# A change to a kernel

A Trainium2 kernel in raw Bass. Each change is traced through the code before it is run; then its result is given, and at the end why.

## The inputs

From the reference program:

~~~python
D_MODEL = 1024
BATCH = 1
SEQ = 256
DEPTH = 2
DEC_BATCH = 8
DEC_SEQ = 4
PAST_LEN = 2048
PAGE_SIZE = 128
D_A = D_MODEL // 2
D_B = D_MODEL // 2
CONV_A_WIDTH = 31
CONV_B_WIDTH = 3
POOL_WINDOWS = (2, 4, 8, 16)
N_POOL_GROUPS = len(POOL_WINDOWS)
POOL_GROUP = D_MODEL // N_POOL_GROUPS
POOL_HIST = max(POOL_WINDOWS) - 1
D_FF = 256 * ((8 * D_MODEL // 3 + 255) // 256)
N_EVEN = (DEPTH + 1) // 2
N_ODD = DEPTH // 2
EPS = 1e-6
kernel_name = "hybrid_conv_pool_macaron_decode_step"
_drawn_inputs = setup_inputs
def setup_inputs(seed: int = 0) -> dict:
    key = jax.random.key(seed)
    ks = jax.random.split(key, 24)
    f32 = jnp.float32
    nrm = lambda k, shape, s: jax.random.normal(k, shape, f32) * s
    return {
        "x_prompt": nrm(ks[0], (BATCH, SEQ, D_MODEL), 1.0),
        "x_sample": nrm(ks[1], (DEC_BATCH, DEC_SEQ, D_MODEL), 1.0),
        "state_conv_a": nrm(ks[2], (N_EVEN, DEC_BATCH, CONV_A_WIDTH - 1, D_A), 0.5),
        "state_conv_b": nrm(ks[3], (N_EVEN, DEC_BATCH, CONV_B_WIDTH - 1, D_B), 0.5),
        "state_pool": nrm(ks[4], (N_ODD, DEC_BATCH, POOL_HIST, D_MODEL), 1.0),
        "norm_g": 1.0 + nrm(ks[5], (DEPTH, 3, D_MODEL), 0.02),
        "ffn_w_in": nrm(ks[6], (DEPTH, 2, D_MODEL, 2 * D_FF), D_MODEL ** -0.5),
        "ffn_w_out": nrm(ks[7], (DEPTH, 2, D_FF, D_MODEL), D_FF ** -0.5),
        "mix_w_in": nrm(ks[8], (N_EVEN, D_MODEL, 2 * D_A + 3 * D_B), D_MODEL ** -0.5),
        "conv_a_w": nrm(ks[9], (N_EVEN, CONV_A_WIDTH, D_A), CONV_A_WIDTH ** -0.5),
        "conv_a_b": nrm(ks[10], (N_EVEN, D_A), 0.02),
        "ln_a_g": 1.0 + nrm(ks[11], (N_EVEN, D_A), 0.02),
        "ln_a_b": nrm(ks[12], (N_EVEN, D_A), 0.02),
        "conv_b_w": nrm(ks[13], (N_EVEN, CONV_B_WIDTH, D_B), CONV_B_WIDTH ** -0.5),
        "mix_w_out": nrm(ks[14], (N_EVEN, D_A + D_B, D_MODEL), (D_A + D_B) ** -0.5),
        "pool_w": nrm(ks[15], (N_ODD, N_POOL_GROUPS, POOL_GROUP, POOL_GROUP), POOL_GROUP ** -0.5),
        "pool_b": nrm(ks[16], (N_ODD, D_MODEL), 0.02),
        "pool_scale": 0.5 + nrm(ks[17], (N_ODD, D_MODEL), 0.05),
        "final_norm_g": 1.0 + nrm(ks[18], (D_MODEL,), 0.02),
    }
def setup_inputs(seed=0):
    import zlib
    import numpy as np
    out = dict(_drawn_inputs(seed))
    spreads = {}
    factors = {'conv_a_b': 3.808, 'ln_a_g': 6.301, 'ln_a_b': 8.0, 'pool_b': 7.922, 'final_norm_g': 2.905}
    for name, (base, spread) in spreads.items():
        noise = np.random.default_rng([zlib.crc32(name.encode()), seed]).standard_normal(out[name].shape)
        drawn = base * np.exp(spread * noise) if base else spread * noise
        out[name] = __import__('jax').numpy.asarray(drawn.astype(out[name].dtype))
    for name, factor in factors.items():
        out[name] = (out[name] * factor).astype(out[name].dtype)
    return out
~~~

## The kernel

This version passes the check below. Parts that the changes do not touch are left out, as marked.

~~~python
from contextlib import ExitStack
import concourse.bass as bass
from concourse import mybir
F32 = mybir.dt.float32
F32R = mybir.dt.float32r
ALU = mybir.AluOpType
ACT = mybir.ActivationFunctionType
P = 128
PROMPT, SEQS, STEP = 256, 8, 4
T = PROMPT + SEQS * STEP
D = 1024
KD = D // P
# ... lines 13 to 15 left out
KA = DA // P
TAPS_A, TAPS_B = 31, 3
HA, HB, HC = TAPS_A - 1, TAPS_B - 1, 15
WINDOWS = (2, 4, 8, 16)
EPS = 1e-6
RING, SLOT = 4, 2048
UNITS = KF // 2
IN_CHUNKS = 2 * UNITS
QUARTERS = 4
Q_SPLIT = ((0, 6), (6, 12), (12, 18), (18, 22))
OUT_CHUNKS = QUARTERS * len(Q_SPLIT)
FFN_CHUNKS = IN_CHUNKS + OUT_CHUNKS
A_UNITS = 10
A_CHUNKS = A_UNITS + 4
FFN_BASE = (0, FFN_CHUNKS + A_CHUNKS, 2 * FFN_CHUNKS + A_CHUNKS, 3 * FFN_CHUNKS + A_CHUNKS + 1)
# ... lines 31 to 43 stand in the diff
def sum_bank(n):
    return 3 if n > 0 else 5
def out_bank(m):
    return 4 + m % 4
def build(nc, a):
    ctx = ExitStack()
    with ctx:
        def sb(name, shape, dt=F32):
            return ctx.enter_context(nc.sbuf_tensor(name, shape, dt))
        def sem(name):
            return ctx.enter_context(nc.semaphore(name))
        w_raw = sb("w_raw", [P, RING, SLOT])
        w_hi = sb("w_hi", [P, RING, SLOT], F32R)
        w_lo = sb("w_lo", [P, RING, SLOT], F32R)
        x = sb("x", [P, KD, T])
        x_hi = sb("x_hi", [P, KD, T], F32R)
# ... lines 60 to 67 stand in the diff
        ones = sb("ones", [P, P])
        ident = sb("ident", [P, P])
        taps_hi = sb("taps_hi", [P, TAPS_A], F32R)
        taps_lo = sb("taps_lo", [P, TAPS_A])
        eps = sb("eps", [P, 1])
        primed = sb("primed", [P, 1])
        par = sb("par_sb", [P, PARAMS])
        bias_scaled = sb("bias_scaled", [P, KD])
        count_i = sb("count_i", [P, HC], mybir.dt.int32)
        inv_count = sb("inv_count", [P, len(WINDOWS), HC])
        head = sb("head", [P, 2, HC])
        mix = sb("mix", [P, 5760])
        psum = ctx.enter_context(nc.psum_tensor("psum", [P, 8, 512], F32))
# ... lines 81 to 86 left out
        y_b = mix[:, y0 + KA * T:y0 + 2 * KA * T].rearrange("p (i n) -> p i n", i=KA)
        ln_sq = y_b
        row_hi, row_lo = (h[:, 0:2, :].rearrange("p a b -> p (a b)")[:, 0:HA + PROMPT] for h in (h_hi, h_lo))
        diag_hi, diag_lo = (
            h[:, KD:KF, :].rearrange("p a b -> p (a b)")[:, 0:TAPS_A * P].rearrange("p (k n) -> p k n", k=TAPS_A)
            for h in (h_hi, h_lo))
# ... lines 93 to 103 stand in the diff
            s = ext[:, i, hist + PROMPT:hist + PROMPT + SEQS * (hist + STEP)]
# ... lines 105 to 112 stand in the diff
        w_high = sem("w_high")
        w_low = sem("w_low")
        w_used = sem("w_used")
# ... lines 116 to 121 left out
        hist_c_landed = sem("hist_c_landed")
# ... lines 123 to 125 left out
        x_new = sem("x_new")
        xg_ready = sem("xg_ready")
        x_high = sem("x_high")
        x_low = sem("x_low")
        squared = sem("squared")
        sum_step = sem("sum_step")
        stat_full = sem("stat_full")
        rms_ready = sem("rms_ready")
        r_ready = sem("r_ready")
# ... lines 135 to 152 left out
        conv_pe_ready = sem("conv_pe_ready")
        ident_zero = sem("ident_zero")
# ... lines 155 to 161 stand in the diff
        y_low = sem("y_low")
        ln_sum_full = sem("ln_sum_full")
        ln_centred = sem("ln_centred")
        ln_squared = sem("ln_squared")
        ln_var_full = sem("ln_var_full")
        ln_std_ready = sem("ln_std_ready")
# ... lines 168 to 179 stand in the diff
        own = sem("own")
        block = ctx.enter_context(nc.Block())
        def x_low_count(n, tiles):
            return KD * SPLIT_NORMS.index(n) + tiles
        def x_new_count(n, tiles):
            return KD * (n - 1) + tiles
        @block.sync
# ... lines 187 to 192 stand in the diff
            def load_in(f, c, half, unit):
                w = a["ffn_w_in"][f // 2, f % 2].rearrange("(k p) (g n) -> p k g n", p=P, g=2)
                dst = w_raw[:, c % RING, :].rearrange("p (k g n) -> p k g n", k=4, g=2)
                k = slice(4 * half, 4 * half + 4)
                cols = bass.ds(unit * 2 * P, 2 * P)
                load(c, dst[:, :, 0, :], w[:, k, 0, cols], dst[:, :, 1, :], w[:, k, 1, cols])
            def first_loads():
                w = a["ffn_w_in"][0, 0].rearrange("(k p) (g n) -> p k g n", p=P, g=2)
                dst = w_raw[:, 0, :].rearrange("p (k g n) -> p k g n", k=4, g=2)
                for half, landed in ((0, w_first), (1, w_landed[0])):
                    k = slice(2 * half, 2 * half + 2)
                    for g in range(2):
                        sp.dma_start(dst[:, k, g, :], w[:, k, g, 0:2 * P]).then_inc(landed, 16)
                    tiles = slice(4 * half, 4 * half + 4)
                    sp.dma_start(x[:, tiles, :], a["x_t"][:, tiles, :]).then_inc(x_landed[half], 16)
            def load_out(f, c, part, quarter):
# ... lines 209 to 211 left out
                dst = w_raw[:, c % RING, 0:(k1 - k0) * 2 * P].rearrange("p (k n) -> p k n", n=2 * P)
                cols = bass.ds(quarter * 2 * P, 2 * P)
                load(c, dst[:, 0:km - k0, :], w[:, k0:km, cols], dst[:, km - k0:k1 - k0, :], w[:, km:k1, cols])
            def ffn(f, small):
                base = FFN_BASE[f]
                if f == 0:
                    first_loads()
# ... lines 219 to 225 stand in the diff
                        slot_free(base + j, 4 * i)
                        load_in(f, base + j, j % 2, 2 * i + j // 2)
                for j in range(4 * (UNITS // 2), IN_CHUNKS):
                    slot_free(base + j)
                    load_in(f, base + j, j % 2, j // 2)
# ... lines 231 to 235 left out
            def mixer_a():
                w = a["mix_w_in"][0].rearrange("(k p) n -> p k n", p=P)
                for v in range(A_UNITS):
                    c = A_BASE + v
                    slot_free(c)
                    dst = w_raw[:, c % RING, :].rearrange("p (k g n) -> p k g n", k=KD, g=2)
# ... lines 242 to 244 left out
                    else:
                        c0 = 2 * DA + (v - 2 * KA) * 2 * P
                        dst = w_raw[:, c % RING, :].rearrange("p (k n) -> p k n", k=KD)
                        load(c, dst[:, 0:4, :], w[:, 0:4, c0:c0 + 2 * P], dst[:, 4:8, :], w[:, 4:8, c0:c0 + 2 * P])
                w = a["mix_w_out"][0].rearrange("(k p) n -> p k n", p=P)
                for o in range(4):
# ... lines 251 to 253 left out
                    dst = w_raw[:, c % RING, :].rearrange("p (k n) -> p k n", k=KA)
                    load(c, dst[:, 0:2, :], w[:, k0:k0 + 2, c0:c0 + 512],
                         dst[:, 2:4, :], w[:, k0 + 2:k0 + 4, c0:c0 + 512])
            def mixer_c():
                slot_free(C_BASE)
                w = a["pool_w"][0].rearrange("g (k p) n -> p (g k) n", p=P)
                dst = w_raw[:, C_BASE % RING, :].rearrange("p (k n) -> p k n", k=KD)
                load(C_BASE, dst[:, 0:4, :], w[:, 0:4, :], dst[:, 4:8, :], w[:, 4:8, :])
            def history_ab():
                for i in range(KA):
                    sp.dma_start(sample_of(ext_a, i, HA, 0, HA), a["hist_a"][:, i, :, :]).then_inc(hist_ab_landed, 16)
                    sp.dma_start(sample_of(ext_b, i, HB, 0, HB), a["hist_b"][:, i, :, :]).then_inc(hist_ab_landed, 16)
            def mixer_a_state():
                sp.wait_ge(a_evacuated, 2 * KA)
                sp.wait_ge(hist_ab_landed, 16 * 2 * KA)
                for i in range(KA):
                    sp.dma_start(a["new_a_prompt"][:, i, :], ext_a[:, i, PROMPT:PROMPT + HA]).then_inc(a_state_out, 16)
                    sp.dma_start(a["new_a_sample"][:, i, :, :], sample_of(ext_a, i, HA, STEP, HA)).then_inc(a_state_out, 16)
                    sp.dma_start(a["new_b_prompt"][:, i, :], ext_b[:, i, PROMPT:PROMPT + HB]).then_inc(a_state_out, 16)
                    sp.dma_start(a["new_b_sample"][:, i, :, :], sample_of(ext_b, i, HB, STEP, HB)).then_inc(a_state_out, 16)
# ... lines 274 to 293 stand in the diff
            sp.wait_ge(out_stored, 16 * KD // 2)
        @block.gpsimd
        def _(pool):
            pool.memset(ones[:, :], 1.0)
            pool.memset(eps[:, :], EPS).then_inc(consts_set, 1)
            pool.memset(ext_a[:, :, 0:HA], 0.0)
            pool.memset(ext_b[:, :, 0:HB], 0.0).then_inc(pads_set, 1)
            pool.iota(count_i[:, :], pattern=[[1, HC]], base=1, channel_multiplier=0).then_inc(count_set, 1)
            def low(c, n, more=0):
                pool.wait_ge(w_high, c + 1 + more)
# ... lines 304 to 310 left out
            def first(c):
                for k in range(4):
# ... lines 313 to 317 left out
                    pool.tensor_tensor(w_lo[:, c, cols], w_raw[:, c, cols], w_hi[:, c, cols].bitcast(F32),
                                       ALU.subtract).then_inc(first_low if k < 3 else w_low, 1)
            def ffn(f):
                base = FFN_BASE[f]
                for j in range(RING):
                    if f == 0 and j < 2:
# ... lines 324 to 329 stand in the diff
                for j in range(4 * (UNITS // 2), IN_CHUNKS):
                    low(base + j, SLOT)
                base += IN_CHUNKS
# ... lines 333 to 338 stand in the diff
                    pool.wait_ge(par_landed, 16)
                    pool.wait_ge(hist_ab_landed, 16 * 2 * KA)
                else:
                    pool.wait_ge(conv_sample_sum, i)
                row = sample_of(ext_a, i, HA, 0)
                under = bass.AP(row.tensor, row.offset, [[5760, P], [HA + STEP, SEQS], [1, STEP], [1, TAPS_A]])
                taps = par[:, PC_WA + TAPS_A * i:PC_WA + TAPS_A * (i + 1)]
                taps = taps.unsqueeze(1).unsqueeze(1).broadcast_to([P, SEQS, STEP, TAPS_A])
                pool.tensor_tensor(tap_prod, under, taps, ALU.mult).then_inc(tap_products, 1)
# ... lines 348 to 371 left out
        def _(act):
            def high(c, i=None):
                if c >= CHUNKS:
                    return
                more = 0 if i is None else i
                n = chunk_cols(c)
                act.wait_ge(w_landed[c % RING], 32 * (c // RING + 1) + 32 * more)
                if c >= RING:
                    act.wait_ge(w_used, c - RING + 1 + RING * more)
                act.activation(w_hi[:, c % RING, 0:n], w_raw[:, c % RING, 0:n], ACT.Copy).then_inc(w_high, 1)
            def norm_tile(n, m):
                if n == 0:
                    act.wait_ge(x_landed[m // 4], 16)
                else:
                    act.wait_ge(x_new, x_new_count(n, m + 1))
                if n in DIRECT_NORMS:
                    act.activation(x_hi[:, m, :], x[:, m, :], ACT.Copy,
                                   scale=pcol(PC_G + KD * n + m)).then_inc(x_high, 1)
                elif n in SPLIT_NORMS:
                    act.wait_ge(xg_ready, KD * (n - 1) + m + 1)
                    b = A_OUT_BANK[m] if n == 2 else out_bank(m)
# ... lines 393 to 401 stand in the diff
                if primes[0]:
                    act.wait_ge(prime_done, primes[0])
                primes[0] += 1
# ... lines 405 to 412 stand in the diff
                act.wait_ge(hid_ready, pairs_before + 1)
                act.activation(h_hi[:, j, :], bank(b), ACT.Copy).then_inc(hid_high, 1)
# ... lines 415 to 420 left out
            def ffn(f):
# ... lines 422 to 439 left out
                prime(ACT.Sqrt)
                for q in range(QUARTERS):
                    for j in range(3):
# ... lines 443 to 449 stand in the diff
                act.activation(h_hi[:, k, :], bank(b), ACT.Copy).then_inc(y_high, 1)
            def mixer_a():
                root(1)
                prime(ACT.Sigmoid)
                high(A_BASE + RING)
                for v in range(A_UNITS):
                    if v > 0:
                        high(A_BASE + RING + v)
                    if v < KA:
                        act.wait_ge(a_gate_scaled, v + 1)
                        act.activation(acted[:, v % 2, :], scaled[:, v % 2, :], ACT.Sigmoid).then_inc(a_gate_acted, 1)
# ... lines 461 to 474 left out
                    for k in range(DIAGS_AT_ONCE * v, min(DIAGS_AT_ONCE * (v + 1), TAPS_A)):
                        act.activation(diag_hi[:, k, :], ident[:, :], ACT.Copy, scale=taps_hi[:, k:k + 1].bitcast(F32))
                        act.activation(diag_lo[:, k, :], ident[:, :], ACT.Copy,
                                       scale=taps_lo[:, k:k + 1]).then_inc(diag_ready, 1)
                act.wait_ge(conv_pe_full, 1)
                act.activation(y_a[:, PE_TILE, 0:PROMPT], bank(4 + PE_TILE, 0, PROMPT), ACT.Identity,
                               bias=pcol(PC_BA + PE_TILE)).then_inc(conv_pe_ready, 1)
# ... lines 482 to 488 left out
                for i in range(KA):
# ... lines 490 to 492 left out
                    act.activation(bank(LN_BANK[i]), y_a[:, i, :], ACT.Silu, bias=pcol(PC_LB + i),
                                   scale=pcol(PC_LG + i)).then_inc(y_ready, 1)
# ... lines 495 to 499 left out
                for m in range(KA):
                    norm_tile(2, m)
                high(A_BASE + A_UNITS + 2 + RING)
                for m in range(KA, KD - 1):
                    norm_tile(2, m)
# ... lines 505 to 525 stand in the diff
            def first(c, k):
                act.wait_ge(w_first if (c, k) in ((0, 0), (0, 1)) else w_landed[c], 32)
                cols = slice(k * 4 * P, (k + 1) * 4 * P)
                act.activation(w_hi[:, c, cols], w_raw[:, c, cols], ACT.Copy).then_inc(first_high if k < 3 else w_high, 1)
# ... lines 530 to 550 left out
        def _(pe):
            def product(b, s, col, hi, lo, k, first, last):
                w_h, w_l = w_hi[:, s, col:col + P], w_lo[:, s, col:col + P]
                pe.matmul(bank(b), w_h, hi[:, k, :], start=first, stop=False)
                pe.matmul(bank(b), w_h, lo[:, k, :], start=False, stop=False)
# ... lines 556 to 561 stand in the diff
                for z in range(4):
                    g, pair = z % 2, z // 2
                    if z == 3 and before_last is not None:
                        before_last()
                    for k in range(4):
                        mm = product(banks + z, c % RING, (2 * k + g) * 2 * P + pair * P, x_hi, x_lo, 4 * half + k,
                                     half == 0 and k == 0, half == 1 and k == 3)
                    if half == 1 and z == 1:
                        mm.then_inc(pair_full, 1)
                mm.then_inc(w_used, 1)
            def first(c):
                for k in range(4):
                    if k < 3:
                        pe.wait_ge(first_low, 3 * c + k + 1)
                    else:
                        pe.wait_ge(w_low, c + 1)
                    pe.wait_ge(x_low, 4 * c + k + 1)
                    for z in range(4):
                        mm = product(z, c, (2 * k + z % 2) * 2 * P + z // 2 * P, x_hi, x_lo, 4 * c + k,
                                     c == 0 and k == 0, c == 1 and k == 3)
                        if c == 1 and k == 3 and z == 1:
                            mm.then_inc(pair_full, 1)
                mm.then_inc(w_used, 1)
            def ffn(f):
                base, n = FFN_BASE[f], FFN_NORM[f]
                if f == 0:
# ... lines 588 to 602 stand in the diff
                            pe.wait_ge(hid_low, 4 * i + (KF * f + j - 2))
                        unit_half(base + j, 4 * (j // 2 % 2), j % 2, 4 * i)
                pe.wait_ge(hid_low, KF * f + 2 * (UNITS - 2))
                unit_half(base + IN_CHUNKS - 2, 0, 0)
                unit_half(base + IN_CHUNKS - 1, 0, 1)
# ... lines 608 to 610 left out
                with pe.Fori(0, QUARTERS // 2) as i:
                    for q in range(2):
                        if nn in SPLIT_NORMS:
                            pe.wait_ge(x_low, 4 * i + x_low_count(nn, 2 * q - 2))
                        else:
                            pe.wait_ge(x_new, 4 * i + x_new_count(nn, 2 * q - 2))
                        for part, (k0, k1) in enumerate(Q_SPLIT):
# ... lines 618 to 621 left out
                            for z in range(2):
                                for k in range(k0, k1):
                                    mm = product(4 + 2 * q + z, c % RING, (k - k0) * 2 * P + z * P, h_hi, h_lo, k,
                                                 k == 0, k == KF - 1)
                            mm.then_inc(w_used, 1)
            def mixer_a():
                for v in range(A_UNITS):
                    c = A_BASE + v
                    banks = 2 * (v % 2)
# ... lines 631 to 661 left out
                for k in range(TAPS_A):
# ... lines 663 to 665 left out
                    mm = pe.matmul(out, diag_lo[:, k, :], row_hi[:, k:k + PROMPT], start=False, stop=k == TAPS_A - 1)
                mm.then_inc(conv_pe_full, 1)
                for i in range(KA):
# ... lines 669 to 673 left out
                    mm = pe.matmul(bank(4), ones[:, :], y_a[:, i, :], start=i == 0, stop=i == KA - 1)
# ... lines 675 to 678 left out
                for i in range(KA):
                    pe.wait_ge(ln_squared, i + 1)
                    mm = pe.matmul(bank(5), ones[:, :], ln_sq[:, i, :], start=i == 0, stop=i == KA - 1)
                mm.then_inc(ln_var_full, 1)
# ... lines 683 to 686 left out
                part(base + 2, range(KA, KD), KA, True)
# ... lines 688 to 704 stand in the diff
            ffn(2)
            mixer_c()
            ffn(3)
            stat(6)
        @block.vector
        def _(dve):
            steps = [0]
            def mark(ins):
                steps[0] += 1
                ins.then_inc(own, 1)
            def settle():
                dve.wait_ge(own, steps[0])
            def xg(n, m):
                b = A_OUT_BANK[m] if n == 2 else out_bank(m)
# ... lines 719 to 724 stand in the diff
                                             in1=x_hi[:, m, :].bitcast(F32), op0=ALU.mult,
                                             op1=ALU.subtract).then_inc(x_low, 1)
                elif n in SPLIT_NORMS:
# ... lines 728 to 739 stand in the diff
                dve.wait_ge(r_ready, n + 1)
            def hidden(f, p, i=0):
# ... lines 742 to 745 left out
                else:
                    dve.wait_ge(w_used, 4 * i + (FFN_BASE[f] + p + 1))
                dve.tensor_tensor(scaled[:, z, :], bank(b), r[:, :], ALU.mult).then_inc(gate_scaled, 1)
                dve.tensor_tensor(bank(b + 1), bank(b + 1), r[:, :], ALU.mult).then_inc(up_scaled, 1)
                dve.wait_ge(gate_acted, count)
                dve.wait_ge(up_scaled, count)
                dve.tensor_tensor(bank(b), bank(b + 1), acted[:, z, :], ALU.mult).then_inc(hid_ready, 1)
# ... lines 753 to 759 stand in the diff
                for p in range(4 * (UNITS // 2), KF):
                    hidden(f, p)
                n = NEXT_NORM[f]
                for q in range(QUARTERS):
                    dve.wait_ge(w_used, FFN_BASE[f] + IN_CHUNKS + 4 * (q + 1))
                    for m in (2 * q, 2 * q + 1):
                        dve.scalar_tensor_tensor(out=x[:, m, :], in0=bank(out_bank(m)), scalar=0.5, in1=x[:, m, :],
                                                 op0=ALU.mult, op1=ALU.add).then_inc(x_new, 1)
# ... lines 768 to 782 left out
            def tap_a(i, k):
                n = CONV_STEPS * i + k
                w = pcol(PC_WA + TAPS_A * i + k)
                src, acc = prompt_of(ext_a, i, HA, k), bank(4 + i, k % 2 * PROMPT, (k % 2 + 1) * PROMPT)
# ... lines 787 to 804 left out
            def conv_b(v):
# ... lines 806 to 815 left out
                for k in range(TAPS_B):
                    settle()
                    w = pcol(PC_WB + TAPS_B * i + k)
                    for src, acc, res in (
# ... lines 820 to 824 left out
                        else:
                            ins = dve.scalar_tensor_tensor(out=res if k == TAPS_B - 1 else acc, in0=src, scalar=w,
# ... lines 827 to 830 left out
            def gate_b(v):
# ... lines 832 to 838 left out
                for t in range(2):
                    b, i = 2 * (v % 2) + t, 2 * (v - 2 * KA) + t
                    dve.wait_ge(y_high, i + 1)
                    ins = dve.tensor_tensor(h_lo[:, KA + i, :], bank(b), h_hi[:, KA + i, :].bitcast(F32), ALU.subtract)
                    ins.then_inc(y_low, 1)
            def mixer_a():
# ... lines 845 to 873 left out
                for i in range(KA):
                    dve.wait_ge(y_high, KA + i + 1)
                    dve.tensor_tensor(h_lo[:, i, :], bank(LN_BANK[i]), h_hi[:, i, :].bitcast(F32),
                                      ALU.subtract).then_inc(y_low, 1)
                def add_out(m):
                    if m % 4 == 3:
                        dve.wait_ge(w_used, A_BASE + A_UNITS + m // 4 * 2 + 2)
                    else:
                        dve.wait_ge(a_out_full, 3 * (m // 4) + m % 4 + 1)
                    dve.tensor_tensor(x[:, m, :], bank(A_OUT_BANK[m]), x[:, m, :], ALU.add).then_inc(x_new, 1)
                    xg(2, m)
                for m in range(KD):
                    add_out(m)
                    if m > 0:
# ... lines 888 to 894 stand in the diff
                settle()
                for g in (3, 2, 1, 0):
                    mark(dve.tensor_scalar(inv_count[:, g, :], inv_count[:, 0, :], float(WINDOWS[g]), None, ALU.min))
# ... lines 898 to 966 stand in the diff
            dve.wait_ge(par_landed, 16)
            for m in range(KD):
                close_tile(0, m)
# ... lines 970 to 977 left out
PE_TILE = KA - 1
# ... lines 979 to 1035 left out
~~~

## The check

Each version is built for the chip and then run in the instruction-level simulator with its race detector on. The run must end, and the outputs must be finite and agree with the reference within bounds. A version can fail by a data race, a semaphore race, a deadlock, NaN or inf, wrong values, a read of memory that it has not written, or a refusal by the build. The simulator fills memory that was never written with NaN and refuses most reads of bytes that still belong to an earlier tile.

## Change 1, to the kernel above

~~~diff
--- before.py
+++ after.py
@@ -31,13 +31,15 @@
 A_BASE = FFN_CHUNKS
 C_BASE = 3 * FFN_CHUNKS + A_CHUNKS
 CHUNKS = C_BASE + 1 + FFN_CHUNKS
-SPLIT_NORMS = (0, 1, 2, 3, 5)
+SPLIT_NORMS = (0, 1, 2, 3, 4, 5)
 DIRECT_NORMS = (0, 5)
 FFN_NORM = (0, 2, 3, 5)
 NEXT_NORM = (1, 3, 4, 6)
+FIRST_IN = 3 * (((0, 0), (1, 0), (0, 1), (1, 1)),) + (((0, 0), (0, 1), (1, 0), (1, 1)),)
 SUM_STEPS = KD - 1
 STAT_BANK, R_BANK = 4, 2
 A_OUT_BANK = (3, 0, 1, 2, 4, 5, 6, 7)
+C_BANK = (0, 1, 2, 3, 5, 6, 7, 4)
 LN_BANK = (4, 5, 7, 4)
 PC_G, PC_WA, PC_BA, PC_LG, PC_LB, PC_WB, PC_PB, PC_PS = 0, 56, 180, 184, 188, 192, 204, 212
 PARAMS = 220
@@ -60,8 +62,8 @@
         x_lo = sb("x_lo", [P, KD, T], F32R)
         h_hi = sb("h_hi", [P, KF, T], F32R)
         h_lo = sb("h_lo", [P, KF, T], F32R)
-        scaled = sb("scaled", [P, 2, T])
-        acted = sb("acted", [P, 2, T])
+        gate_buf = sb("gate_buf", [P, 4, T])
+        scaled, acted = gate_buf[:, 0:2, :], gate_buf[:, 2:4, :]
         norm_buf = sb("norm_buf", [P, 4, T])
         squares, rms, square_sum = norm_buf[:, 0:2, :], norm_buf[:, 2, :], norm_buf[:, 3, :]
         r = sb("r", [P, T])
@@ -93,11 +95,21 @@
         n_prod = SEQS * STEP * TAPS_A
         tap_prod = norm_buf[:, :, :].rearrange("p a b -> p (a b)")[:, 0:n_prod].rearrange(
             "p (s t k) -> p s t k", s=SEQS, t=STEP)
+        n_hist = SEQS * HC
+        n_tail = HC + SEQS * STEP
         ec_w = HC + PROMPT + SEQS * (HC + STEP)
-        ext_c = mix[:, 0:KD * ec_w].rearrange("p (i n) -> p i n", i=KD)
-        win = [mix[:, (KD + 2 * z) * ec_w:(KD + 2 * z + 2) * ec_w].rearrange("p (i n) -> p i n", i=2)
-               for z in range(2)]
-        y_out = mix[:, 0:KD * T].rearrange("p (i n) -> p i n", i=KD)
+        taken = [0]
+        def of_mix(tiles, n):
+            taken[0] += tiles * n
+            return mix[:, taken[0] - tiles * n:taken[0]].rearrange("p (i n) -> p i n", i=tiles)
+        state_c = of_mix(KD, SEQS * (HC + STEP)).rearrange("p i (s n) -> p (i s) n", s=SEQS)
+        prompt_tail = of_mix(KD, HC)
+        xg_tail = of_mix(KD, n_tail)
+        y_out = mix[:, taken[0]:taken[0] + KD * T].rearrange("p (i n) -> p i n", i=KD)
+        ext_c = of_mix(KD, ec_w)
+        c_squares = of_mix(2, T)
+        win = [buf[:, :, :].rearrange("p a b -> p (a b)")[:, 0:2 * ec_w].rearrange("p (i n) -> p i n", i=2)
+               for buf in (gate_buf, norm_buf)]
         def prompt_of(ext, i, hist, at, n=PROMPT):
             return ext[:, i, at:at + n]
         def sample_of(ext, i, hist, at, n=STEP):
@@ -105,8 +117,13 @@
             return s.rearrange("p (s n) -> p s n", s=SEQS)[:, :, at:at + n]
         def bank(b, lo=0, hi=T):
             return psum[:, b, lo:hi]
+        def square_total(n):
+            return square_sum if n == 5 else bank(sum_bank(n))
+        def squares_of(n):
+            return c_squares if n == 5 else squares
         def sample_cols(ap):
             return ap.rearrange("p (s n) -> p s n", s=SEQS)
+        late_stat = psum[:, STAT_BANK:STAT_BANK + 2, T:T + T // 2]
         def pcol(c):
             return par[:, c:c + 1]
         w_landed = [sem(f"w_landed{i}") for i in range(RING)]
@@ -155,7 +172,6 @@
         ident_set = sem("ident_set")
         conv_sample_sum = sem("conv_sample_sum")
         conv_sample = sem("conv_sample")
-        x_biased = sem("x_biased")
         prime_done = sem("prime_done")
         y_ready = sem("y_ready")
         y_high = sem("y_high")
@@ -168,12 +184,11 @@
         ln_scaled = sem("ln_scaled")
         a_out_full = sem("a_out_full")
         a_state_out = sem("a_state_out")
-        c_h_ready = sem("c_h_ready")
-        window_step = sem("window_step")
-        pooled_ready = sem("pooled_ready")
-        pooled_high = sem("pooled_high")
-        pooled_low = sem("pooled_low")
-        c_out_full = sem("c_out_full")
+        c_full = sem("c_full")
+        c_hist_ready = sem("c_hist_ready")
+        c_evacuated = sem("c_evacuated")
+        tail_ready = sem("tail_ready")
+        state_ready = sem("state_ready")
         c_state_out = sem("c_state_out")
         y_done = sem("y_done")
         out_stored = sem("out_stored")
@@ -187,6 +202,8 @@
         def _(sp):
             def slot_free(c, more=0):
                 sp.wait_ge(w_low, c - RING + 1 + more)
+                if c == C_BASE + RING:
+                    sp.wait_ge(w_used, C_BASE + 1)
             def load(c, dst0, src0, dst1, src1):
                 sp.dma_start(dst0, src0).then_inc(w_landed[c % RING], 16)
                 sp.dma_start(dst1, src1).then_inc(w_landed[c % RING], 16)
@@ -219,7 +236,7 @@
                 for j in range(1 if f == 0 else 0, RING):
                     if f > 0:
                         slot_free(base + j)
-                    load_in(f, base + j, j % 2, j // 2)
+                    load_in(f, base + j, *FIRST_IN[f][j])
                 small()
                 with sp.Fori(0, UNITS // 2 - 1) as i:
                     for j in range(RING, 2 * RING):
@@ -274,20 +291,19 @@
             def history_c():
                 sp.wait_ge(a_state_out, 16 * 4 * KA)
                 sp.wait_ge(y_low, KD)
-                for m in range(KD):
-                    sp.dma_start(sample_of(ext_c, m, HC, 0, HC), a["hist_c"][:, m, :, :]).then_inc(hist_c_landed, 16)
+                sp.dma_start(state_c[:, :, 0:HC], a["hist_c"].rearrange("p i s n -> p (i s) n")).then_inc(hist_c_landed, 16)
             def mixer_c_state():
-                sp.wait_ge(c_h_ready, KD)
-                for m in range(KD):
-                    sp.dma_start(a["new_c_prompt"][:, m, :], ext_c[:, m, PROMPT:PROMPT + HC]).then_inc(c_state_out, 16)
-                    sp.dma_start(a["new_c_sample"][:, m, :, :], sample_of(ext_c, m, HC, STEP, HC)).then_inc(c_state_out, 16)
+                sp.wait_ge(state_ready, 2)
+                sp.dma_start(a["new_c_prompt"], prompt_tail).then_inc(c_state_out, 16)
+                sp.dma_start(a["new_c_sample"].rearrange("p i s n -> p (i s) n"),
+                             state_c[:, :, STEP:HC + STEP]).then_inc(c_state_out, 16)
             ffn(0, history_ab)
             mixer_a()
             ffn(1, mixer_a_state)
             ffn(2, history_c)
             mixer_c()
             ffn(3, mixer_c_state)
-            sp.wait_ge(c_state_out, 16 * 2 * KD)
+            sp.wait_ge(c_state_out, 32)
             for m in range(0, KD, 2):
                 sp.wait_ge(y_done, m + 2)
                 sp.dma_start(a["y_t"][:, m:m + 2, :], y_out[:, m:m + 2, :]).then_inc(out_stored, 16)
@@ -324,6 +340,8 @@
                         first(j)
                     else:
                         low(base + j, SLOT)
+                    if f == 3 and j == 2:
+                        new_state_c()
                 with pool.Fori(0, UNITS // 2 - 1) as i:
                     for j in range(RING, 2 * RING):
                         low(base + j, SLOT, 4 * i)
@@ -333,6 +351,16 @@
                 with pool.Fori(0, QUARTERS) as q:
                     for j in range(RING):
                         low(base + j, (Q_SPLIT[j][1] - Q_SPLIT[j][0]) * 2 * P, 4 * q)
+            def new_state_c():
+                pool.wait_ge(tail_ready, KD)
+                pool.wait_ge(r_ready, 5)
+                pool.wait_ge(hist_c_landed, 16)
+                tail_r = r[:, PROMPT - HC:PROMPT].unsqueeze(1).broadcast_to([P, KD, HC])
+                pool.tensor_tensor(prompt_tail, xg_tail[:, :, 0:HC], tail_r, ALU.mult).then_inc(state_ready, 1)
+                sample_r = sample_cols(r[:, PROMPT:T]).unsqueeze(1).broadcast_to([P, KD, SEQS, STEP])
+                pool.tensor_tensor(state_c[:, :, HC:HC + STEP].rearrange("p (i s) n -> p i s n", s=SEQS),
+                                   xg_tail[:, :, HC:n_tail].rearrange("p i (s n) -> p i s n", s=SEQS),
+                                   sample_r, ALU.mult).then_inc(state_ready, 1)
             def tap_product(i):
                 pool.wait_ge(a_evacuated, i + 1)
                 if i == 0:
@@ -393,9 +421,12 @@
                     act.activation(x_hi[:, m, :], bank(b), ACT.Copy).then_inc(x_high, 1)
                 if m == 0 and n == 2:
                     act.wait_ge(x_low, x_low_count(n, 1))
+                if n == 4:
+                    act.activation(xg_tail[:, m, :], x[:, m, PROMPT - HC:T], ACT.Copy,
+                                   scale=pcol(PC_G + KD * n + m)).then_inc(tail_ready, 1)
                 if m >= 3:
                     act.wait_ge(sum_step, SUM_STEPS * n + m - 2)
-                dst = bank(sum_bank(n)) if m == 0 else squares[:, m % 2, :]
+                dst = square_total(n) if m == 0 else squares_of(n)[:, m % 2, :]
                 act.activation(dst, x[:, m, :], ACT.Square).then_inc(squared, 1)
             primes = [0]
             def prime(func):
@@ -405,8 +436,10 @@
                 act.activation(primed[:, :], eps[:, :], func).then_inc(prime_done, 1)
             def root(n):
                 act.wait_ge(stat_full, n + 1)
-                act.activation(rms, bank(STAT_BANK), ACT.Sqrt, bias=eps[:, :],
-                               scale=1.0 / D).then_inc(rms_ready, 1)
+                dst, src = rms, bank(STAT_BANK)
+                if n == 5:
+                    dst, src = rms.rearrange("p (z n) -> p z n", z=2), late_stat
+                act.activation(dst, src, ACT.Sqrt, bias=eps[:, :], scale=1.0 / D).then_inc(rms_ready, 1)
             def hidden(f, b, z, j, pairs_before):
                 act.wait_ge(gate_scaled, pairs_before + 1)
                 act.activation(acted[:, z, :], scaled[:, z, :], ACT.Silu).then_inc(gate_acted, 1)
@@ -443,7 +476,7 @@
                         high(base + 4 * q + j + RING)
                     for m in (2 * q, 2 * q + 1):
                         norm_tile(NEXT_NORM[f], m)
-                    if q == QUARTERS - 1 and NEXT_NORM[f] not in SPLIT_NORMS:
+                    if q == QUARTERS - 1 and NEXT_NORM[f] in (4, 6):
                         root(NEXT_NORM[f])
                     high(base + 4 * q + 3 + RING)
             def split_y(k, b):
@@ -505,21 +538,17 @@
                 norm_tile(2, KD - 1)
                 high(A_BASE + A_UNITS + 3 + RING)
             def mixer_c():
-                for g in range(4):
-                    tiles = (2 * g, 2 * g + 1)
-                    for m in tiles:
-                        act.wait_ge(c_h_ready, m + 1)
-                        act.activation(x[:, m, :], x[:, m, :], ACT.Identity,
-                                       bias=bias_scaled[:, m:m + 1]).then_inc(x_biased, 1)
-                    if g > 1:
-                        norm_tile(5, 2 * g - 4)
-                        norm_tile(5, 2 * g - 3)
-                    for m in tiles:
-                        act.wait_ge(pooled_ready, m + 1)
-                        act.activation(h_hi[:, m, :], bank(m % 2), ACT.Copy).then_inc(pooled_high, 1)
-                for m in range(KD - 4, KD):
+                for m in range(KD):
+                    if m < 6:
+                        act.wait_ge(c_full, m // 2 + 1)
+                    else:
+                        act.wait_ge(w_used, C_BASE + 1)
+                    act.activation(sample_of(ext_c, m, HC, 0, HC),
+                                   bank(C_BANK[m], T, T + n_hist).rearrange("p (s n) -> p s n", s=SEQS),
+                                   ACT.Copy, scale=pcol(PC_PS + m)).then_inc(c_hist_ready, 1)
+                high(C_BASE + RING)
+                for m in range(KD):
                     norm_tile(5, m)
-                high(C_BASE + RING)
             act.dma_start(par[:, :], a["par"]).then_inc(par_landed, 16)
             act.wait_ge(consts_set, 1)
             prime(ACT.Sqrt)
@@ -556,6 +585,12 @@
                 return pe.matmul(bank(b), w_l, hi[:, k, :], start=False, stop=last)
             def stat(n):
                 pe.wait_ge(sum_step, SUM_STEPS * (n + 1))
+                if n == 5:
+                    for z in range(2):
+                        mm = pe.matmul(late_stat[:, z, :], ones[:, :], square_sum[:, z * T // 2:(z + 1) * T // 2],
+                                       start=True, stop=True)
+                    mm.then_inc(stat_full, 1)
+                    return
                 pe.matmul(bank(STAT_BANK), ones[:, :], square_sum, start=True, stop=True).then_inc(stat_full, 1)
             def unit_half(c, banks, half, more=0, before_last=None):
                 pe.wait_ge(w_low, c + 1 + more)
@@ -588,15 +623,24 @@
                     first(0)
                     stat(n)
                     first(1)
+                elif f == 3:
+                    pe.wait_ge(x_low, x_low_count(n, 4))
+                    unit_half(base, 0, 0)
+                    pe.wait_ge(c_evacuated, KD)
+                    unit_half(base + 1, 4, 0)
+                    pe.wait_ge(x_low, x_low_count(n, KD))
+                    unit_half(base + 2, 0, 1, before_last=lambda: stat(n))
+                    unit_half(base + 3, 4, 1)
                 else:
                     pe.wait_ge(x_low, x_low_count(n, 4))
                     unit_half(base, 0, 0, before_last=lambda: pe.wait_ge(sum_step, SUM_STEPS * (n + 1)))
                     pe.wait_ge(x_low, x_low_count(n, KD))
                     stat(n)
                     unit_half(base + 1, 0, 1)
-                pe.wait_ge(r_ready, n + 1)
-                unit_half(base + 2, 4, 0)
-                unit_half(base + 3, 4, 1)
+                if f < 3:
+                    pe.wait_ge(r_ready, n + 1)
+                    unit_half(base + 2, 4, 0)
+                    unit_half(base + 3, 4, 1)
                 with pe.Fori(0, UNITS // 2 - 1) as i:
                     for j in range(4, 8):
                         if j % 2 == 0:
@@ -688,17 +732,24 @@
                 pe.wait_ge(w_low, base + 4)
                 part(base + 3, range(KA, KD), 0, False)
             def mixer_c():
-                stat(4)
                 pe.wait_ge(w_low, C_BASE + 1)
+                pe.wait_ge(hist_c_landed, 16)
                 for g in range(4):
-                    pe.wait_ge(pooled_low, 2 * g + 2)
-                    if g >= 2:
-                        pe.wait_ge(x_low, x_low_count(5, 2 * g - 2))
+                    if g == 1:
+                        stat(4)
+                    if g == 3:
+                        pe.wait_ge(rms_ready, 5)
+                    pe.wait_ge(x_low, x_low_count(4, (2, 4, 8, 8)[g]))
                     for z in range(2):
+                        b, s = C_BANK[2 * g + z], C_BASE % RING
                         for k in range(2):
-                            mm = product(out_bank(2 * g + z), C_BASE % RING, (2 * g + k) * 2 * P + z * P, h_hi, h_lo,
-                                         2 * g + k, k == 0, k == 1)
-                    mm.then_inc(c_out_full if g < 3 else w_used, 1)
+                            i, col = 2 * g + k, (2 * g + k) * 2 * P + z * P
+                            product(b, s, col, x_hi, x_lo, i, k == 0, k == 1)
+                        for k in range(2):
+                            i, col = 2 * g + k, (2 * g + k) * 2 * P + z * P
+                            mm = pe.matmul(bank(b, T, T + n_hist), w_raw[:, s, col:col + P],
+                                           state_c[:, SEQS * i:SEQS * (i + 1), 0:HC], start=k == 0, stop=k == 1)
+                    mm.then_inc(c_full if g < 3 else w_used, 1)
             ffn(0)
             mixer_a()
             ffn(1)
@@ -719,6 +770,9 @@
                 dve.wait_ge(x_new, x_new_count(n, m + 1))
                 dve.tensor_scalar(bank(b), x[:, m, :], pcol(PC_G + KD * n + m), None, ALU.mult).then_inc(xg_ready, 1)
             def close_tile(n, m):
+                low_part(n, m)
+                add_squares(n, m)
+            def low_part(n, m):
                 if n in DIRECT_NORMS:
                     dve.wait_ge(x_high, x_low_count(n, m + 1))
                     dve.scalar_tensor_tensor(out=x_lo[:, m, :], in0=x[:, m, :], scalar=pcol(PC_G + KD * n + m),
@@ -728,12 +782,13 @@
                     b = A_OUT_BANK[m] if n == 2 else out_bank(m)
                     dve.wait_ge(x_high, x_low_count(n, m + 1))
                     dve.tensor_tensor(x_lo[:, m, :], bank(b), x_hi[:, m, :].bitcast(F32), ALU.subtract).then_inc(x_low, 1)
+            def add_squares(n, m):
                 if m > 0:
                     dve.wait_ge(squared, KD * n + m + 1)
                     if m > 1:
                         dve.wait_ge(sum_step, SUM_STEPS * n + m - 1)
-                    dst = square_sum if m == KD - 1 else bank(sum_bank(n))
-                    dve.tensor_tensor(dst, bank(sum_bank(n)), squares[:, m % 2, :], ALU.add).then_inc(sum_step, 1)
+                    dst = square_sum if m == KD - 1 else square_total(n)
+                    dve.tensor_tensor(dst, square_total(n), squares_of(n)[:, m % 2, :], ALU.add).then_inc(sum_step, 1)
             def inverse(n, dst):
                 dve.wait_ge(rms_ready, n + 1)
                 dve.reciprocal(dst, rms).then_inc(r_ready, 1)
@@ -753,7 +808,11 @@
                 dve.wait_ge(hid_high, count)
                 dve.tensor_tensor(h_lo[:, j, :], bank(b), h_hi[:, j, :].bitcast(F32), ALU.subtract).then_inc(hid_low, 1)
             def ffn(f):
+                if f == 3:
+                    dve.wait_ge(state_ready, 2)
                 inverse(FFN_NORM[f], r[:, :])
+                if f == 3:
+                    dve.wait_ge(w_used, FFN_BASE[f] + 3)
                 with dve.Fori(0, UNITS // 2) as i:
                     for p in range(4):
                         hidden(f, p, i)
@@ -888,7 +947,6 @@
                         close_tile(2, m - 1)
                 close_tile(2, KD - 1)
             def mixer_c():
-                dve.wait_ge(a_state_out, 16 * 4 * KA)
                 mark(dve.memset(ext_c[:, :, 0:HC], 0.0))
                 dve.wait_ge(count_set, 1)
                 mark(dve.tensor_copy(inv_count[:, 0, :], count_i[:, :]))
@@ -898,69 +956,66 @@
                 settle()
                 mark(dve.reciprocal(inv_count[:, :, :], inv_count[:, :, :]))
                 mark(dve.tensor_tensor(bias_scaled[:, :], par[:, PC_PB:PC_PB + KD], par[:, PC_PS:PC_PS + KD], ALU.mult))
-                inverse(4, bank(R_BANK))
-                dve.wait_ge(hist_c_landed, 16 * KD)
+                inverse(4, r[:, :])
                 settle()
-                def normalised(m):
-                    g = pcol(PC_G + KD * 4 + m)
-                    mark(dve.scalar_tensor_tensor(out=prompt_of(ext_c, m, HC, HC), in0=x[:, m, 0:PROMPT], scalar=g,
-                                                  in1=bank(R_BANK, 0, PROMPT), op0=ALU.mult, op1=ALU.mult))
-                    dve.scalar_tensor_tensor(out=sample_of(ext_c, m, HC, HC), in0=sample_cols(x[:, m, PROMPT:T]),
-                                             scalar=g, in1=sample_cols(bank(R_BANK, PROMPT, T)), op0=ALU.mult,
-                                             op1=ALU.mult).then_inc(c_h_ready, 1)
-                def pooled_rest(g):
-                    for m in (2 * g, 2 * g + 1):
-                        dve.wait_ge(pooled_high, m + 1)
-                        dve.tensor_tensor(h_lo[:, m, :], bank(m % 2), h_hi[:, m, :].bitcast(F32),
-                                          ALU.subtract).then_inc(pooled_low, 1)
-                def residual(g):
-                    if g < 3:
-                        dve.wait_ge(c_out_full, g + 1)
-                    else:
-                        dve.wait_ge(w_used, C_BASE + 1)
-                    for m in (2 * g, 2 * g + 1):
-                        dve.wait_ge(x_biased, m + 1)
-                        dve.scalar_tensor_tensor(out=x[:, m, :], in0=bank(out_bank(m)), scalar=pcol(PC_PS + m),
-                                                 in1=x[:, m, :], op0=ALU.mult, op1=ALU.add).then_inc(x_new, 1)
-                    close_tile(5, 2 * g)
-                    close_tile(5, 2 * g + 1)
+                def scaled_out(m):
+                    b, ps = C_BANK[m], pcol(PC_PS + m)
+                    if m % 2 == 0:
+                        if m < 6:
+                            dve.wait_ge(c_full, m // 2 + 1)
+                        else:
+                            dve.wait_ge(w_used, C_BASE + 1)
+                    mark(dve.scalar_tensor_tensor(out=prompt_of(ext_c, m, HC, HC), in0=bank(b, 0, PROMPT), scalar=ps,
+                                                  in1=r[:, 0:PROMPT], op0=ALU.mult, op1=ALU.mult))
+                    dve.scalar_tensor_tensor(out=sample_of(ext_c, m, HC, HC), in0=sample_cols(bank(b, PROMPT, T)),
+                                             scalar=ps, in1=sample_cols(r[:, PROMPT:T]), op0=ALU.mult,
+                                             op1=ALU.mult).then_inc(c_evacuated, 1)
+                def less_own(m):
+                    bias = bias_scaled[:, m:m + 1]
+                    mark(dve.scalar_tensor_tensor(out=x[:, m, 0:PROMPT], in0=x[:, m, 0:PROMPT], scalar=bias,
+                                                  in1=prompt_of(ext_c, m, HC, HC), op0=ALU.add, op1=ALU.subtract))
+                    mark(dve.scalar_tensor_tensor(out=sample_cols(x[:, m, PROMPT:T]), in0=sample_cols(x[:, m, PROMPT:T]),
+                                                  scalar=bias, in1=sample_of(ext_c, m, HC, HC), op0=ALU.add,
+                                                  op1=ALU.subtract))
                 for g, w in enumerate(WINDOWS):
+                    tiles = (2 * g, 2 * g + 1)
+                    for m in tiles:
+                        scaled_out(m)
+                    if g > 0:
+                        for m in tiles:
+                            close_tile(5, m - 2)
+                    dve.wait_ge(c_evacuated, 2 * g + 2)
+                    dve.wait_ge(c_hist_ready, 2 * g + 2)
+                    settle()
                     src, tile, n, z = ext_c, slice(2 * g, 2 * g + 2), 1, 0
-                    normalised(2 * g)
-                    normalised(2 * g + 1)
-                    dve.wait_ge(c_h_ready, 2 * g + 2)
-                    settle()
-                    if g > 0:
-                        dve.wait_ge(pooled_ready, 2 * g)
                     while n < w:
                         first = 2 * n - 1
                         mark(dve.tensor_tensor(win[z][:, :, first:ec_w], src[:, tile, first:ec_w],
                                                src[:, tile, first - n:ec_w - n], ALU.add))
+                        if n == 1:
+                            for m in tiles:
+                                less_own(m)
                         settle()
                         src, tile, n, z = win[z], slice(0, 2), 2 * n, 1 - z
-                    mark(dve.tensor_tensor(head[:, 0, :], src[:, 0, HC:2 * HC], inv_count[:, g, :], ALU.mult))
-                    mark(dve.tensor_tensor(head[:, 1, :], src[:, 1, HC:2 * HC], inv_count[:, g, :], ALU.mult))
-                    if g > 0:
-                        pooled_rest(g - 1)
-                        dve.wait_ge(pooled_low, 2 * g)
-                    if g > 1:
-                        residual(g - 2)
-                    settle()
-                    for m in (2 * g, 2 * g + 1):
-                        b = m % 2
-                        mark(dve.tensor_tensor(bank(b, 0, HC), head[:, b, :], ext_c[:, m, HC:2 * HC], ALU.subtract))
-                        mark(dve.scalar_tensor_tensor(out=bank(b, HC, PROMPT), in0=src[:, b, 2 * HC:HC + PROMPT],
-                                                      scalar=1.0 / w, in1=ext_c[:, m, 2 * HC:HC + PROMPT],
-                                                      op0=ALU.mult, op1=ALU.subtract))
-                        dve.scalar_tensor_tensor(out=sample_cols(bank(b, PROMPT, T)), in0=sample_of(src, b, HC, HC),
-                                                 scalar=1.0 / w, in1=sample_of(ext_c, m, HC, HC),
-                                                 op0=ALU.mult, op1=ALU.subtract).then_inc(pooled_ready, 1)
-                pooled_rest(3)
-                residual(2)
-                residual(3)
+                    for t in range(2):
+                        mark(dve.tensor_tensor(head[:, t, :], src[:, t, HC:2 * HC], inv_count[:, g, :], ALU.mult))
+                    for t, m in enumerate(tiles):
+                        mark(dve.scalar_tensor_tensor(out=x[:, m, HC:PROMPT], in0=src[:, t, 2 * HC:HC + PROMPT],
+                                                      scalar=1.0 / w, in1=x[:, m, HC:PROMPT],
+                                                      op0=ALU.mult, op1=ALU.add))
+                        mark(dve.scalar_tensor_tensor(out=sample_cols(x[:, m, PROMPT:T]), in0=sample_of(src, t, HC, HC),
+                                                      scalar=1.0 / w, in1=sample_cols(x[:, m, PROMPT:T]),
+                                                      op0=ALU.mult, op1=ALU.add))
+                        if t == 0:
+                            head_set = steps[0] - 2
+                        dve.wait_ge(own, head_set)
+                        dve.tensor_tensor(x[:, m, 0:HC], head[:, t, :], x[:, m, 0:HC], ALU.add).then_inc(x_new, 1)
+                for m in tiles:
+                    low_part(5, m)
+                for m in tiles:
+                    add_squares(5, m)
             def final():
                 inverse(6, bank(R_BANK))
-                dve.wait_ge(c_state_out, 16 * 2 * KD)
                 for m in range(KD):
                     dve.scalar_tensor_tensor(out=y_out[:, m, :], in0=x[:, m, :], scalar=pcol(PC_G + KD * 6 + m),
                                              in1=bank(R_BANK), op0=ALU.mult, op1=ALU.mult).then_inc(y_done, 1)
~~~

### Trace

1. Hunks in order.
- Constants: `SPLIT_NORMS` gains 4; `FIRST_IN` and `C_BANK` are new.
- Buffers: `scaled` and `acted` become views of `gate_buf`. `mix` is recut into `state_c`, `prompt_tail`, `xg_tail`, `ext_c`, `c_squares`, with `y_out` over `ext_c`. `win` moves into `gate_buf` and `norm_buf`.
- Helpers: `square_total`, `squares_of`, and `late_stat` (banks 4 and 5, columns 288 to 431).
- Semaphores: `x_biased`, `c_h_ready`, `window_step`, the pooled ones and `c_out_full` go; `c_full`, `c_hist_ready`, `c_evacuated`, `tail_ready`, `state_ready` come.
- SP: an extra wait in `slot_free`, the `FIRST_IN` order, one history DMA, two state DMAs.
- Pool: `new_state_c` after the third chunk of FFN 3.
- ACT: `xg_tail` copies, norm 5 squares, `root(5)` from `late_stat`, history copies in `mixer_c`.
- PE: split `stat(5)`, new start of FFN 3, new `mixer_c`.
- DVE: `close_tile` in two parts, `inverse(4)` into `r`, pooling after the projection, dropped state waits.

2. Do the cuts of `mix` fit? `state_c` takes 8·8·19 = 1216, `prompt_tail` 120, `xg_tail` 376, so 1712. `ec_w` = 15+256+152 = 423, so `ext_c` takes 3384, to 5096; `c_squares` takes 576, to 5672 of 5760. `y_out` runs from 1712 to 4016, so it overlaps only `ext_c` and no state buffer. That closes the removed `c_state_out` wait in `final`.

3. Does `win` spoil live data? 2·423 = 846 columns lie in each 1152-column buffer. In `norm_buf` that covers `squares` and most of `rms`, while `square_sum` starts at 864 and stays free. `inverse(4)` ends with `dve.wait_ge(r_ready, n + 1)`, so `rms` has been read before `win[1]` is written. Norm 5 squares go to `c_squares`, and its running sum to `square_sum`. The first ACT write there follows `root(4)`, hence the matmul that read the old sum. These overlaps close.

4. Do the counts follow norm 4 into `SPLIT_NORMS`? `index(4)` is 4 and `index(5)` is now 5, so norm 4 covers 33 to 40 of `x_low` and norm 5 covers 41 to 48. `xg_ready` for norm 4 asks KD·3+m+1, after norms 1, 2 and 3; norm 5 is direct and skips it. The DVE lines that call `xg` for the next norm are left out.

5. Can `mixer_c` hang? ACT's `root(4)` waits for `stat(4)`, which PE issues at g = 1. PE before that needs `w_low` at C_BASE+1, the history and four norm 4 tiles. The ACT step `high(base + 4 * q + j + RING)` at q = 3, j = 0 converts C_BASE before `root(4)`. At g = 3 PE waits for `rms_ready` 5, given by `root(4)` after `stat(4)`. `high(C_BASE + RING)` follows ACT's wait for `w_used` C_BASE+1. No cycle shows.

6. Are the projection banks free? The pairs are 0,1; 2,3; 5,6; 7,4. Bank 3 holds the norm 4 sum until `sum_step` 35, for which `stat(4)` waits before g = 1. Banks 5 and 6 carried norm 4 tiles and are taken only after all eight `x_low`. Bank 4 is rewritten at g = 3 after `rms_ready` 5.

7. Does the history group in columns 288 to 407 harm the projection in columns 0 to 287? For each bank the x products finish at `k == 1` before the fp32 matmul with `start=k == 0` begins. A starting matmul clears bits, not data, and nothing adds to the first group afterwards. `w_raw` stays intact through SP's added wait for `w_used` at C_BASE+1. Safe.

8. Is pooling after projection arithmetically sound? It is linear. `scaled_out` multiplies by the pool scale and `r`, and the history copy by the scale alone, since history is already normalised. `less_own` subtracts the own term and adds the bias; the windows are added to x. Columns 0 to 14 use `head` and the rest 1/w.

9. Who reads x, `r` and the tail late? ACT copies `xg_tail` before `root(4)`. Pool waits for `tail_ready` 8, `r_ready` 5 and the history, then writes state. DVE waits for `state_ready` 2 before `inverse` rewrites `r`. The SP state DMAs wait for the same 2.

10. Next the start of FFN 3. `FIRST_IN[3]` gives (half 0, unit 0), (half 0, unit 1), (half 1, unit 0), (half 1, unit 1), and PE follows it:
   - `unit_half(base, 0, 0)` opens groups in banks 0 to 3.
   - `unit_half(base + 1, 4, 0)` opens groups in banks 4 to 7; the first matmul per bank starts, none stops.
   - `unit_half(base + 2, 0, 1, before_last=lambda: stat(n))` closes banks 0 to 3.
   - `unit_half(base + 3, 4, 1)` must add the second half into banks 4 to 7.
   Are the old contents of banks 4 to 7 consumed? `c_evacuated` 8 covers DVE, and ACT's history copies precede its `norm_tile(5, 0)`, hence the `x_low` PE has awaited. DVE's new wait for `w_used` at base+3 covers unit 0 finishing one chunk later.

11. Where does `stat(5)` land? Inside the third call, at z == 3, it issues two matmuls into `late_stat[:, z, :]` with `start=True, stop=True`: bank 4, then bank 5, columns 288 to 431. The groups of base+1 in those banks are still half done in columns 0 to 287. Does disjointness in columns protect them? The Trainium skill's PSUM page says a starting matmul clears the written bits over the whole 2 KiB bank in every quadrant it writes, whichever columns it names. The output has 128 partitions, so all four quadrants of banks 4 and 5 lose their bits.

12. What follows in bank 4? `unit_half(base + 3, 4, 1)` has half = 1, so `half == 0 and k == 0` is false for every k. Its first matmul at z = 0, `start=False`, finds clear bits and overwrites. The k = 0 to 3 products of half 0 vanish, and bank 5 (z = 1) goes the same way. Those banks are gate and up of the third hidden tile of FFN 3: both are projections over only half of D. Banks 6 and 7 stay right. PE runs matmuls in program order, so on a chip this happens on every schedule. The wrong, finite tile passes through `w_out` into every output column.

13. A second concern: ACT's `root(5)` reads `late_stat` in banks 4 and 5 while PE may go on to base+3 in the same banks. The old `pe.wait_ge(r_ready, n + 1)` now runs only for `f < 3`, and nothing printed orders these two. The bytes are disjoint, but the PSUM page forbids two engines on one bank and quadrant at once. ACT's history copies and DVE's `scaled_out` similarly read one bank with no order. These overlaps depend on timing, and on the detector judging by bank rather than by bytes.

14. Weighing: the lost partial sums of steps 11 and 12 hold on every schedule; the bank overlaps of step 13 are possible. Buffers, counts and state hand-offs close. The likely outcome is a run that ends with finite but wrong `y_t`; a reported bank conflict is the runner-up.

Verdict before the run: it gives wrong values (chance of passing: 14 in 100).

### Result

The version failed with a data race.

~~~text
PsumBankConflict: PSUM bank conflict (core 0): DVE READ(psum) and the earlier Activation READ(psum) both use PSUM bank 0, partitions 0-31, and nothing orders them: the earlier instruction is Activation instruction #462 and engine DVE is only synchronized with Activation instructions through #460.
Prior Instruction I-2099 : ACT Activation wait:S[c_full]>=1 out=[dt.float32@mix_set+1983:[[5760, 128], [19, 8], [1, 15]]] in=[dt.float32@psum_set+288:[[4096, 128], [1, 120]], 0, dt.float32@par_sb_set+212:[[220, 128], [1, 1]], 0] func=ActivationFunctionType.Copy  update:S[c_hist_ready]++1
Current Instruction I-7590 : DVE TensorScalarPtr wait:S[c_full]>=1 out=[dt.float32@mix_set+1727:[[5760, 128], [1, 256]]] in=[dt.float32@psum_set:[[4096, 128], [1, 256]], dt.float32@par_sb_set+212:[[220, 128], [1, 1]], dt.float32@r_set:[[288, 128], [1, 256]]] op0=AluOpType.mult reverse0=False op1=AluOpType.mult reverse1=False apply_transpose=False is_tensor_scalar_addr=False is_scalar_tensor_tensor=True is_tensor_tensor_scan=False negate_second_output=False  update:S[own]++1
~~~

## Trying a fix

Step 13 holds: ACT #462, I-2099, is tile 0's history copy (psum+288); DVE I-7590 is its `scaled_out` prompt read. Both await only `c_full` 1 on bank 0. DVE must await `c_hist_ready`. Moving `late_stat` to closed, idle banks 0 and 1 also cures steps 11, 12 and `root(5)`.

~~~diff
--- before.py
+++ after.py
@@ -124,5 +124,5 @@
         def sample_cols(ap):
             return ap.rearrange("p (s n) -> p s n", s=SEQS)
-        late_stat = psum[:, STAT_BANK:STAT_BANK + 2, T:T + T // 2]
+        late_stat = psum[:, 0:2, T:T + T // 2]
         def pcol(c):
             return par[:, c:c + 1]
@@ -961,4 +961,5 @@
                 def scaled_out(m):
                     b, ps = C_BANK[m], pcol(PC_PS + m)
+                    dve.wait_ge(c_hist_ready, m + 1)
                     if m % 2 == 0:
                         if m < 6:
~~~

ACT's history loop waits for no DVE pooling, so the added wait makes no cycle. At z == 3 the groups in banks 0 and 1 are complete, so `start=True` loses no sum; DVE first touches them after `rms_ready` 6, and PE reuses them after `hid_low`. Columns end at 432 of 512. The remaining risk is another hidden race in the recut buffers or the left-out norm lines; passing is more likely than not. Chance of passing: 77 in 100.

The patched version passed the check.

The run confirms that the two edits together satisfy the check; neither was tested alone, and the patched version was not run on a chip. The added wait cures the reported pair by ordering each DVE read after ACT's copy from that bank. The later `dve.wait_ge(c_hist_ready, 2 * g + 2)` is now redundant but harmless. The `late_stat` move keeps the split `stat(5)`, but the passing run does not prove that it was needed.

## Why change 1 failed

The deciding rule is in the Trainium skill's PSUM page and in the message: two engines may not use one bank and quadrant together, even for reads of disjoint columns. The page measured ScalarE-read with VectorE-read colliding on 20 of 20 executes, so a chip run would be harmed whenever these reads overlap. Before the change, `pooled_ready` and `pooled_high` handed each pooled bank from DVE to ACT and back.

The trace in hindsight. Step 13 named the pair but treated the overlap as dependent on timing and on whether the detector judges by bank; step 14 ranked it below the lost sums. The PSUM page it cited already says that disjoint columns, and read with read, collide. The detector asks for order, and equal `c_full` waits give none. `mixer_c()` also precedes `ffn(3)`, so the conflict is met before any wrong output can be compared. Within `mixer_c`, `x_low` is awaited for two norm 4 tiles at g = 0, and the wait for four comes only after `stat(4)`, which itself waits for `sum_step` 35. Step 5's finding of no cycle is unaffected.

Steps 11 and 12 follow from the skill's rule on written bits, but no run showed that result: the race stopped the failing version first, and the patched version had already moved `late_stat`. In banks 0 and 1 the starting matmuls come after those banks' groups are complete, so cleared bits lose no sum there. The same move takes `root(5)` off the banks that PE writes in `unit_half(base + 3, 4, 1)`, the other unordered pair of step 13.

To carry over. When a change packs a second result into spare columns of a PSUM bank and has another engine evacuate it, check that the two evacuating engines are ordered wherever they access the same bank and quadrant, even if both only read; waiting on one shared producer semaphore does not order them.
